# A change to a kernel

A Trainium2 kernel in raw Bass. Each change is traced through the code before it is run; then its result is given, and at the end why.

## The inputs

From the reference program:

~~~python
D_MODEL = 1024
BATCH = 1
SEQ = 512
DEPTH = 2
DEC_BATCH = 8
DEC_SEQ = 1
PAST_LEN = 4096
PAGE_SIZE = 128
N_MIXERS = 2
N_RET_LAYERS = (DEPTH + N_MIXERS - 1) // N_MIXERS
N_GDN_LAYERS = DEPTH // N_MIXERS
RET_HEADS = 4
RET_DK = D_MODEL // RET_HEADS
RET_DV = 2 * RET_DK
RET_IN = 2 * RET_HEADS * RET_DK + 2 * RET_HEADS * RET_DV
RET_CHUNK = 64
ROPE_BASE = 10000.0
GDN_HEADS = 8
GDN_DK = 128
GDN_DV = 128
GDN_QKV = GDN_HEADS * (2 * GDN_DK + GDN_DV)
GDN_IN = GDN_QKV + GDN_HEADS * GDN_DV + 2 * GDN_HEADS
CONV_W = 4
GDN_CHUNK = 64
D_FF = 2816
EPS = 1e-6
kernel_name = 'retention_gdn_macaron_decode_step'
_drawn_inputs = setup_inputs
def setup_inputs(seed: int = 0) -> dict:
    key = jax.random.key(seed)
    ks = jax.random.split(key, 17)
    f32 = jnp.float32
    def nrm(k, shape, scale):
        return jax.random.normal(k, shape, f32) * scale
    x_prompt = nrm(ks[0], (BATCH, SEQ, D_MODEL), 1.0)
    x_sample = nrm(ks[1], (DEC_BATCH, DEC_SEQ, D_MODEL), 1.0)
    state_ret = nrm(ks[2], (N_RET_LAYERS, DEC_BATCH, RET_HEADS, RET_DK, RET_DV), 1.0)
    state_gdn = nrm(ks[3], (N_GDN_LAYERS, DEC_BATCH, GDN_HEADS, GDN_DK, GDN_DV), 0.5)
    state_gdn_conv = nrm(ks[4], (N_GDN_LAYERS, DEC_BATCH, CONV_W - 1, GDN_QKV), 1.0)
    norm_g = 1.0 + nrm(ks[5], (DEPTH, 3, D_MODEL), 0.05)
    ffn_gu = nrm(ks[6], (DEPTH, 2, D_MODEL, 2 * D_FF), D_MODEL ** -0.5)
    ffn_down = nrm(ks[7], (DEPTH, 2, D_FF, D_MODEL), D_FF ** -0.5)
    ret_w_in = nrm(ks[8], (N_RET_LAYERS, D_MODEL, RET_IN), D_MODEL ** -0.5)
    ret_w_out = nrm(ks[9], (N_RET_LAYERS, RET_HEADS * RET_DV, D_MODEL), (RET_HEADS * RET_DV) ** -0.5)
    gdn_w_in = nrm(ks[10], (N_GDN_LAYERS, D_MODEL, GDN_IN), D_MODEL ** -0.5)
    gdn_conv_w = nrm(ks[11], (N_GDN_LAYERS, CONV_W, GDN_QKV), CONV_W ** -0.5)
    gdn_a_log = jnp.log(jax.random.uniform(ks[12], (N_GDN_LAYERS, GDN_HEADS), f32, 1.0, 16.0))
    dt = jnp.exp(jax.random.uniform(ks[13], (N_GDN_LAYERS, GDN_HEADS), f32, math.log(1e-3), math.log(1e-1)))
    gdn_dt_bias = dt + jnp.log(-jnp.expm1(-dt))
    gdn_norm_w = 1.0 + nrm(ks[14], (N_GDN_LAYERS, GDN_DV), 0.05)
    gdn_w_out = nrm(ks[15], (N_GDN_LAYERS, GDN_HEADS * GDN_DV, D_MODEL), (GDN_HEADS * GDN_DV) ** -0.5)
    final_g = 1.0 + nrm(ks[16], (D_MODEL,), 0.05)
    return {'x_prompt': x_prompt, 'x_sample': x_sample, 'state_ret': state_ret, 'state_gdn': state_gdn,
            'state_gdn_conv': state_gdn_conv, 'norm_g': norm_g, 'ffn_gu': ffn_gu, 'ffn_down': ffn_down,
            'ret_w_in': ret_w_in, 'ret_w_out': ret_w_out, 'gdn_w_in': gdn_w_in, 'gdn_conv_w': gdn_conv_w,
            'gdn_a_log': gdn_a_log, 'gdn_dt_bias': gdn_dt_bias, 'gdn_norm_w': gdn_norm_w,
            'gdn_w_out': gdn_w_out, 'final_g': final_g}
def setup_inputs(seed=0):
    import zlib
    import numpy as np
    out = dict(_drawn_inputs(seed))
    spreads = {}
    factors = {'gdn_norm_w': 2.707}
    for name, (base, spread) in spreads.items():
        noise = np.random.default_rng([zlib.crc32(name.encode()), seed]).standard_normal(out[name].shape)
        drawn = base * np.exp(spread * noise) if base else spread * noise
        out[name] = __import__('jax').numpy.asarray(drawn.astype(out[name].dtype))
    for name, factor in factors.items():
        out[name] = (out[name] * factor).astype(out[name].dtype)
    return out
~~~

## The kernel

This version passes the check below. Parts that the changes do not touch are left out, as marked.

~~~python
from contextlib import ExitStack
import concourse.bass as bass
from concourse import mybir
F32 = mybir.dt.float32
F32R = mybir.dt.float32r
ALU = mybir.AluOpType
ACT = mybir.ActivationFunctionType
P = 128
D, SEQ, DEC = 1024, 512, 8
KT = D // P
NTOK = SEQ + DEC
HALF = NTOK // 2
# ... lines 13 to 19 left out
LOW = 32
# ... lines 21 to 26 left out
    def did(self, name):
        assert self.names[self.seen % len(self.names)] == name, (name, self.names[self.seen % len(self.names)])
        self.seen += 1
        return 1
# ... lines 31 to 40 left out
GH, GG, GC, LV = 8, 4, 4, 6
# ... lines 42 to 49 left out
def pairs(before, level, late, samples=None, early={}, norm={}):
    out = []
    for p in range(2):
        both = (2 * p, 2 * p + 1)
        extra = lambda at_: norm.get(at_, "").split() if p else []
        out += extra("start")
        for i, group in enumerate(before):
            for c in both:
                out += [f"{n}.{c}" for n in group.split()]
                out += extra(f"before{i}.{c}")
        for l in range(1, LV + 1):
            for group in level:
                if group == "a" and l == LV:
                    out += extra("last level")
                for c in both:
                    out += [f"{n}{l - (n == 'b')}.{c}" for n in group.split() if not (l == 1 and n == "b")]
                    if group == "a" and l in early and c % 2 == 0:
                        out += [f"os{GC * p + b}" for b in early[l]]
            if samples and l in samples:
                out += [f"{n}{p}" for n in samples[l][0].split()]
                out += [f"{n}{GC * p + b}" for b in samples[l][1] for n in samples[l][2].split()]
            out += extra(f"level{l}")
        for group in late:
            for c in both:
                for n in group.split():
                    out += [f"{n}.{c}"] + extra(f"{n}.{c}")
    return " ".join(out)
# ... lines 77 to 80 left out
PRE_A = Steps("e na beta ebc cd kd ea")
TURN_AFTER = {n: n - 1 for n in range(1, 13)}
LENGTH_AFTER = {n: n - 2 for n in range(2, 10)}
SPREAD_AFTER = {12: [0], 13: [1, 2, 3], 14: [4, 5, 6, 7]}
GDN_T = Steps(" ".join([
    "ct", " ".join((f"cs{TURN_AFTER[n]} " if n in TURN_AFTER else "") + (f"ln{LENGTH_AFTER[n]} " if n in LENGTH_AFTER else "")
                   + " ".join(f"bc{m}" for m in SPREAD_AFTER.get(n, [])) for n in range(16)),
    pairs(["br kt vt kk", "qk mt"], ["b t", "a"], ["u wk", "w o s"],
          early={3: (0,), 5: (2,)}, samples={1: ("r", (), ""), 2: ("", (0, 1), "wr"), 3: ("", (1,), "os"), 4: ("", (2, 3), "wr"), 5: ("", (3,), "os")},
          norm={"before0.2": each(4, "nnA"), "last level": each(4, "nbA"), "w.2": "hu0", "s.2": "hu1", "w.3": "hu2"}),
# ... lines 91 to 101 stand in the diff
    pairs(["eb kb d1 kd vb", "d2", "mt"], ["b t"], ["u wk", "oc"],
          norm={"start": each(4, "sqA"), "before1.3": "sz rtA", "wk.2": "hiA0 hiA1"}),
    each(4, "sqB"), "rtB", each(4, "hiB")]))
GDN_P = Steps(" ".join([
    pairs(["n1"], ["l"], ["s2"], {2: ("", (0, 1), "se"), 4: ("", (2, 3), "se")})]))
class Phase:
    def __init__(self, kind, slots, units, cols, norm, index):
        self.per_slot, self.per_unit = max(slots, units) // slots, max(slots, units) // units
        self.kind, self.slots, self.units, self.cols, self.norm, self.index = kind, slots, units, cols, norm, index
    def slot_done(self, k):
# ... lines 112 to 144 left out
def build(nc, a, outs):
    with ExitStack() as ctx:
# ... lines 147 to 156 left out
        ident = sb("ident", [P, P])
        ones = sb("ones", [P, P])
# ... lines 159 to 162 left out
        sq = sb("sq", [P, 2, NTOK])
        rinv = sb("rinv", [P, NTOK])
        ps = ctx.enter_context(nc.psum_tensor("ps", [P, 8, 512], F32))
# ... lines 166 to 203 left out
        c_stored = sem("c_stored")
# ... lines 205 to 213 left out
        def heads(ap):
            return ap.rearrange("p (h o) -> p h o", o=1).broadcast_to([P, ap.shape[1], P])
        def every(ap):
            return ap.rearrange("p (o n) -> p o n", o=1).broadcast_to([P, GG, P])
        def blocks(ap, l, odd):
            return ap.rearrange("p (m two j) -> p m two j", two=2, j=2 ** l)[:, :, odd, :]
# ... lines 220 to 223 left out
        def spread(n):
            return gpick[:, n:n + 1].broadcast_to([LOW + GH, P])
        def by_two(bank):
            return ps[:, bank, :].rearrange("p (h n) -> p h n", h=2)
        def by_head(bank, n=P):
            return ps[:, bank, 0:GG * n].rearrange("p (h n) -> p h n", h=GG)
# ... lines 230 to 232 left out
        with ExitStack() as st:
# ... lines 234 to 257 left out
            with ExitStack() as scores:
                ktok = sb("ktok", [P, 4, RK], stack=scores)
                pt = sb("pt", [P, 1280], stack=scores)
            yl = sb("yl", [P, 4, NTOK], F32R, stack=st)
        with ExitStack() as st:
# ... lines 263 to 288 left out
            small = sb("small", [P, 7, 5, GH], stack=st)
# ... lines 290 to 306 left out
            with ExitStack() as sc:
                names = "d1 d2 eb kb kd vb m mt t1 la lb u".split()
                chain = [{n: sb(f"{n}_{x_}", [P, GG, P], stack=sc) for n in names} for x_ in range(2)]
                for ch in chain:
                    ch["dd"], ch["wk"] = ch["u"], ch["lb"]
        gsq, roots_o, rst_o = gk, gv[0:GH, 0, :], gyl[0:LOW + GH, 1, :]
        part = {"A": slice(0, 2 * P), "B": slice(2 * P, NTOK)}
        def weighed(b):
            return (sq[:, 0, 0:RV], sq[:, 1, 0:RV], ssq[:, 0:RV], spare[:] if b < RING else osum[:])[b % RING]
        def value_bank(b):
            return b if b < RING else 4 + b % 2
        wt = ssq[:, 0:GG * DEC].rearrange("p (h b) -> p h b", h=GG)
        dg = [sq[:, n, 0:GG * P].rearrange("p (h n) -> p h n", h=GG) for n in range(2)]
        ut, negup, biglo = (gcon[:, n * P:(n + 1) * P] for n in range(3))
# ... lines 321 to 333 left out
        def _(sp):
            sp.dma_start(ident[:], a["c_ident"]).then_inc(consts, 16)
# ... lines 336 to 394 left out
            for t0, t1 in Y_PARTS:
                sp.wait_ge(y_out, 2 * t1)
                for c in range(4):
                    sp.dma_start(outs[0][0, c * P:(c + 1) * P, t0 * P:t1 * P], y_tok[:, c, t0 * P:t1 * P]).then_inc(y_stored, 16)
# ... lines 399 to 401 left out
        def _(pool):
            nc.gpsimd.memset(ones[:], 1.0).then_inc(ones_set, 1)
            nc.gpsimd.memset(eps[:], EPS).then_inc(ones_set, 1)
            def sum_squares(m):
                if m:
                    pool.wait_ge(ssq_sum, m)
                for t in range(KT):
                    pool.wait_ge(x_sq, KT * m + t + 1)
                    if t == 0:
                        nc.gpsimd.tensor_copy(ssq[:], sq[:, t % 2, :]).then_inc(x_ssq, 1)
                    else:
                        pool.wait_ge(x_ssq, KT * m + t)
                        nc.gpsimd.tensor_tensor(ssq[:], ssq[:], sq[:, t % 2, :], ALU.add).then_inc(x_ssq, 1)
# ... lines 415 to 417 left out
            def ret_body(ph, h):
                def state(dram, b):
                    return dram[b, bass.ds(h, 1)].rearrange("h p t e -> p (h t) e")
                first = isinstance(h, int) and h == 0
# ... lines 422 to 436 left out
                for e in range(4):
                    pool.wait_ge(ret_a, RET_A(f"sq{e}", h))
# ... lines 439 to 474 left out
            def gdn_body(ph, g):
                T, V, A, Q = GDN_T, GDN_V, GDN_A, GDN_P
                h0 = g * GG
# ... lines 478 to 487 left out
                pool.wait_ge(gdn_a, A("cse2", g))
                cols = lambda o: o.rearrange("j (y n) -> j y n", y=3)[:, :, h0 * P:(h0 + GG) * P]
                pool.dma_start(cols(outs[4][0, 0]), c_out[0:3]).then_inc(c_stored, 16)
                for b in range(DEC):
                    pool.dma_start(cols(outs[7][0, b]), c_out[4 + 4 * b:7 + 4 * b]).then_inc(c_stored, 16)
                add = lambda o, i0, i1, op: nc.gpsimd.tensor_tensor(o, i0, i1, op)
                for p in range(2):
                    both = [(2 * p + x_, chain[x_]) for x_ in range(2)]
# ... lines 496 to 498 left out
                    for c, ch in both:
                        pool.wait_ge(gdn_v, V(f"dd.{c}", g))
                        if p == 0:
                            pool.wait_ge(c_stored, 144 * (g + 1))
                        add(ch["d1"][:], ch["dd"][:], every(biglo), ALU.add).then_inc(gdn_p, Q.did(f"n1.{c}"))
                    for l in range(1, LV + 1):
                        for c, ch in both:
                            if l < 3:
                                pool.wait_ge(gdn_v, V(f"m0.{c}" if l == 2 else f"L.{c}", g))
                            if l > 2:
                                pool.wait_ge(gdn_t, T(f"t{l - 2}.{c}", g))
                            add(ch["lb" if l % 2 else "la"][:], ch["d1"][:], every(levels[l]), ALU.mult).then_inc(gdn_p, Q.did(f"l{l}.{c}"))
                        if l in (2, 4):
                            for b in range(GC * p + l - 2, GC * p + l):
# ... lines 513 to 515 left out
                                add(mine, mine, heads(eab[:, 0, h0:h0 + GG, b]), ALU.mult).then_inc(gdn_p, Q.did(f"se{b}"))
                    for c, ch in both:
                        pool.wait_ge(gdn_v, V("s0" if c == 0 else f"S.{c - 1}", g))
                        add(gs2[:], gs[:], heads(cdrep[:, c, h0:h0 + GG]), ALU.mult).then_inc(gdn_p, Q.did(f"s2.{c}"))
                    for b in range(GC * p, GC * p + GC):
                        pool.wait_ge(gdn_v, V(f"sn{b}", g))
# ... lines 522 to 528 left out
                pool.wait_ge(gdn_v, V("S.3", g))
                pool.dma_start(outs[3][0, 0, h0:h0 + GG].rearrange("h p e -> p h e"), gs[:]).then_inc(gs_stored, 16)
# ... lines 531 to 556 left out
        def _(pe):
            pe.wait_ge(consts, 48)
            nc.tensor.transpose(ps[:, 7, 0:56], gain_rows[:, :], ident[0:56, 0:56]).then_inc(gains_turned, 1)
            pe.wait_ge(x_landed, 32)
            for t in range(KT):
# ... lines 562 to 568 left out
                nc.tensor.transpose(ps[:, b + 1, 0:DEC], xin_s[:, t * P:(t + 1) * P],
                                    ident[0:DEC, 0:DEC]).then_inc(parts_done, 1)
# ... lines 571 to 589 left out
            def ret_body(ph, h):
                def slot(j):
                    pe.wait_ge(w_low, ph.slot0 + RET_SLOTS * h + j + 1)
                first = isinstance(h, int) and h == 0
                for j in range(4):
                    if first and j == 0:
# ... lines 596 to 602 left out
                if first:
                    pe.wait_ge(ssq_root, ph.norm)
# ... lines 605 to 613 left out
                def turn_k(c, name):
                    for n in range(2):
                        for t in range(2):
                            m_ = nc.tensor.transpose(ps[:, 7, (2 * n + t) * P:(2 * n + t + 1) * P],
                                                     rk[:, t, (c + n) * P:(c + n + 1) * P], ident[:])
                    m_.then_inc(ret_t, RET_T.did(name))
                def turn_v(c):
                    for e in range(4):
                        m_ = nc.tensor.transpose(ps[:, 4 + c, e * P:(e + 1) * P], rv[:, e, c * P:(c + 1) * P], ident[:])
# ... lines 623 to 634 left out
                for e in range(4):
                    m_ = nc.tensor.transpose(ps[0:DEC, 7, e * P:(e + 1) * P], rv[:, e, SEQ:NTOK], ident[:])
                m_.then_inc(ret_t, RET_T.did("vs"))
                pe.wait_ge(ret_a, RET_A("vs", h))
                def value(b):
# ... lines 640 to 645 left out
                    both = pick[:, b:b + 1].broadcast_to([LOW + DEC, P])
                    nc.tensor.matmul(ps[:, value_bank(b), :], both, vst[:], start=True, stop=True)\
                        .then_inc(ret_t, RET_T.did(f"b{b}"))
                for e in range(4):
                    for jb in range(4):
                        m_ = nc.tensor.matmul(ps[:, 4 + e, jb * P:SEQ], vtok[:, jb, e * P:(e + 1) * P],
                                              pt[:, off[jb]:off[jb] + SEQ - P * jb], start=jb == 0, stop=jb == 3)
# ... lines 653 to 656 left out
                for t in range(2):
                    pe.wait_ge(ret_a, RET_A(f"sq{t}", h))
# ... lines 659 to 664 left out
                nc.tensor.matmul(ps[:, 6, :], ones[:], osum[:], start=True, stop=True).then_inc(ret_t, RET_T.did("n"))
                def query(b):
# ... lines 667 to 669 left out
                    for e in range(4):
                        m_ = nc.tensor.matmul(ps[:, 7, e * DEC + b:e * DEC + b + 1], weighed(b)[:, e * P:(e + 1) * P],
                                              ones[:, 0:1], start=True, stop=True)
# ... lines 673 to 675 left out
                for g in range(4):
# ... lines 677 to 703 left out
                    else:
# ... lines 705 to 707 left out
                        for e in range(4):
                            m_ = nc.tensor.matmul(ps[:, 6, 0:DEC], ones[:], osq_s[:, e, :], start=e == 0, stop=e == 3)
# ... lines 710 to 726 left out
            def first_units(ph, paired):
                pe.wait_ge(w_low, ph.slot0 + 1)
                for t in range(KT):
                    if t == 3:
                        norm_sum(ph.norm - 1)
                    pe.wait_ge(x_low, KT * (ph.norm - 1) + t + 1)
# ... lines 733 to 748 left out
            def gdn_pre(ph):
                pe.wait_ge(pre_landed, 112)
                nc.tensor.transpose(ps[:, 4, 0:96], conv_rows[:, :], ident[0:96, 0:96]).then_inc(pre_t, PRE_T.did("cw"))
# ... lines 752 to 757 left out
            def gdn_pre_after(n):
                if n == 2:
                    pe.wait_ge(pre_v, PRE_V("bf", 0))
                    pe.wait_ge(gdn_a, GDN_A("ctc", 0))
                    for c, at_ in enumerate((0, P, 2 * P, 3 * P, NTOK - P)):
                        m_ = nc.tensor.transpose(ps[:, 6, c * 16:(c + 1) * 16], ba_rows[:, at_:at_ + P], ident[0:2 * GH, 0:2 * GH])
                    m_.then_inc(pre_t, PRE_T.did("tb"))
                if n == 5:
                    pe.wait_ge(pre_v, PRE_V("a", 0))
                    a_tok = small[:, 5, 0:4, :].rearrange("p c h -> p (c h)")
                    nc.tensor.matmul(ps[:, 6, 128:160], ut, a_tok, start=True, stop=True).then_inc(pre_t, PRE_T.did("bcol"))
                    nc.tensor.matmul(ps[:, 6, 160:192], ones[:], a_tok, start=True, stop=True).then_inc(pre_t, PRE_T.did("blast"))
                if n == 8:
                    pe.wait_ge(pre_v, PRE_V("smb", 0))
                    nc.tensor.matmul(ps[:, 6, 256:384], ones[:], sm[:].rearrange("p a h b -> p (a h b)"), start=True, stop=True)\
                        .then_inc(pre_t, PRE_T.did("smp"))
            def gdn_body(ph, g):
                T, V, A, Q = GDN_T, GDN_V, GDN_A, GDN_P
                h0 = g * GG
                def v(name):
                    pe.wait_ge(gdn_v, V(name, g))
                def act_(name):
                    pe.wait_ge(gdn_a, A(name, g))
                def did(m_, name):
                    m_.then_inc(gdn_t, T.did(name))
                def turn(n):
                    v(f"ux{n}")
                    if n in (4, 8):
                        act_(f"cse{n // 4 - 1}")
                    did(nc.tensor.transpose(ps[0:TAIL, 7, (n % 4) * P:(n % 4 + 1) * P], uu[:, n % 2, SEQ:U_LEN], ident[:]), f"cs{n}")
                def lengths(n):
                    act_(f"sq{n}")
# ... lines 790 to 792 left out
                    for h in range(2):
                        m_ = nc.tensor.matmul(ps[0:GH, 4 + h, 0:HALF], gather(n), sq[:, n % 2, h * HALF:(h + 1) * HALF],
                                              start=n == 0, stop=n == 7)
                    did(m_, f"ln{n}")
                def spread_out(n):
                    if n == 0:
                        v("rl")
                    if n == 1:
                        act_("cse2")
# ... lines 802 to 807 left out
                if g == 0:
                    pe.wait_ge(ssq_root, ph.norm)
# ... lines 810 to 812 left out
                for n in range(12):
                    m_ = nc.tensor.transpose(ps[:, 6, n * 24:(n + 1) * 24], c_in[:, n // 4, (n % 4) * P:(n % 4 + 1) * P], ident[0:24, 0:24])
# ... lines 815 to 835 left out
                    nc.tensor.matmul(o, hi_w, gyh[:, t, at_], start=t == 0, stop=False)
                    nc.tensor.matmul(o, hi_w, gyl[:, t, at_], start=False, stop=False)
                    return nc.tensor.matmul(o, lo_w, gyh[:, t, at_], start=False, stop=t == GG - 1)
                def first_half(n):
                    if n % 4 == 0:
                        pe.wait_ge(w_low, ph.slot0 + GDN_SLOTS * g + 8 + n // 4 + 1)
                    if n == 0:
                        v("loA1")
                    if n >= 2:
                        v(f"xa{n - 2}")
# ... lines 846 to 851 stand in the diff
                    if l == 1:
                        if step == 0:
                            v("pt.1" if p == 0 else "pt.3")
                        for b in (GC * p + step,) if step < 2 else (GC * p + 2, GC * p + 3):
                            pe.wait_ge(g_landed[b % RING], 32 * g + 16 * p + 16)
                            for h in range(GG):
                                m_ = nc.tensor.matmul(ps[:, 1, h * GC + b % GC:h * GC + b % GC + 1], g_ring[:, b % RING, h, :],
                                                      gk[:, h, SEQ + b:SEQ + b + 1], start=True, stop=True)
                        if step == 2:
# ... lines 861 to 868 stand in the diff
                            for h in range(GG):
                                m_ = nc.tensor.matmul(ps[:, 5 - 4 * (b % 2), h:h + 1], g_ring[:, b % RING, h, :],
                                                      gq[:, h, SEQ + b:SEQ + b + 1], start=True, stop=True)
                            did(m_, f"os{b}")
                for p in range(2):
                    both = [(2 * p + x_, 4 - 4 * x_, chain[x_]) for x_ in range(2)]
                    if p:
                        v("S.1")
                        act_("oc.1")
                    for c, bb, ch in both:
                        at_ = slice(c * P, (c + 1) * P)
# ... lines 880 to 887 stand in the diff
                            did(m_, f"{name}.{c}")
                        if c == 3:
                            v("ssA")
                        for h in range(GG):
                            m_ = nc.tensor.matmul(ps[:, bb + 3, h * P:(h + 1) * P], gk[:, h, at_], gk[:, h, at_], start=True, stop=True)
                        did(m_, f"kk.{c}")
                        if c == 2:
                            for h in range(GG):
                                act_(f"sqA{h}")
                                did(nc.tensor.matmul(ps[0:GH, 3, part["A"]], gather(h), gsq[:, h, part["A"]], start=h == 0, stop=h == GG - 1),
                                    f"nnA{h}")
                    for c, bb, ch in both:
                        at_ = slice(c * P, (c + 1) * P)
                        act_(f"kd.{c}")
# ... lines 902 to 904 left out
                        act_(f"vb.{c}")
                        v(f"m0.{c}")
                        for h in range(GG):
                            m_ = nc.tensor.transpose(ps[:, bb + 2, h * P:(h + 1) * P], ch["m"][:, h, :], ident[:])
                        did(m_, f"mt.{c}")
                    def four(bank, left, right, name):
                        for h in range(GG):
                            m_ = nc.tensor.matmul(ps[:, bank, h * P:(h + 1) * P], left[:, h, :], right[:, h, :], start=True, stop=True)
                        did(m_, name)
                    for l in range(1, LV + 1):
                        for c, bb, ch in both:
                            pe.wait_ge(gdn_p, Q(f"l{l}.{c}", g))
                            if l == 1:
                                act_(f"mt.{c}")
                            else:
                                v(f"a{l - 1}.{c}")
                                for h in range(GG):
                                    m_ = nc.tensor.transpose(ps[:, bb + 2, h * P:(h + 1) * P], ch["mt"][:, h, :], ident[:])
                                did(m_, f"b{l - 1}.{c}")
                                act_(f"t{l - 1}.{c}")
                            four(bb + 3, ch["lb" if l % 2 else "la"], ch["mt"], f"t{l}.{c}")
                        sample_step(p, l, 0)
                        if p and l == LV:
                            v("oz7")
                            v("rlA")
                            for h in range(GG):
                                did(nc.tensor.matmul(ps[:, 5 - 4 * (h // 2), (h % 2) * 2 * P:(h % 2 + 1) * 2 * P], spread(h), rst_o[:, part["A"]],
                                                     start=True, stop=True), f"nbA{h}")
                        for c, bb, ch in both:
                            act_(f"t{l}.{c}")
                            if l == 1:
                                v(f"dd.{c}")
# ... lines 937 to 943 stand in the diff
                        v(f"oz{GC * p + GC - 1}")
                        if p:
                            v(f"yA{c - 2}")
                        four(bb + 1, ch["mt"], ch["vb"], f"u.{c}")
                        act_(f"t{LV}.{c}")
                        four(bb + 3, ch["kb"], ch["mt"], f"wk.{c}")
                    for c, bb, ch in both:
                        act_(f"wk.{c}")
                        v("s0" if c == 0 else f"S.{c - 1}")
                        four(bb, ch["wk"], gs, f"w.{c}")
                        if p:
                            first_half(2 * (c - 2))
                        act_(f"u.{c}")
                        v(f"W.{c}")
                        v(f"qd.{c}")
# ... lines 959 to 963 left out
                        four(bb + 2, ch["kd"], ch["u"], f"s.{c}")
                        if c == 2:
                            act_("wk.3")
# ... lines 967 to 969 left out
                for h in range(GG):
                    act_(f"sqB{h}")
                    if h == 0:
                        v("W.2")
# ... lines 974 to 977 left out
                v("W.3")
                v("S.2")
# ... lines 980 to 994 left out
            for ph in phases:
# ... lines 996 to 1004 left out
                if ph.kind == "gate_up":
                    def body(i, last):
                        for s in range(2):
                            k = ph.slot0 + 2 * i + s
                            pe.wait_ge(w_low, k + 1)
                            if isinstance(i, int) and i == 0 and s == 0:
                                for t in range(KT):
                                    if t == (3 if ph.index else KT - 1):
                                        norm_sum(ph.norm)
                                    pe.wait_ge(x_low, KT * ph.norm + t + 1)
# ... lines 1015 to 1027 left out
                if ph.kind == "down":
                    pe.wait_ge(h_low, FT * (ph.index + 1))
                    def body(i, last):
# ... lines 1031 to 1040 left out
            for t in range(KT):
# ... lines 1042 to 1045 left out
                for c in range(4):
                    nc.tensor.transpose(ps[:, b, c * P:(c + 1) * P], yy[:, t, c * P:(c + 1) * P], ident[:])
                nc.tensor.transpose(ps[0:DEC, b + 1, 0:P], yy[:, t, SEQ:NTOK], ident[:]).then_inc(y_turned, 1)
        @block.scalar
        def _(act):
# ... lines 1051 to 1055 left out
            def scaled(m, t, q, initial=True):
# ... lines 1057 to 1061 left out
                nc.scalar.activation(sq[:, q, :], x[:, t, :], ACT.Square).then_inc(x_sq, 1)
# ... lines 1063 to 1071 left out
            def ret_body(ph, h, last):
                def split_next(j):
                    if not (last and j == RET_SLOTS - 1 and not ph.next_cols):
                        cols = ph.next_cols if last and j == RET_SLOTS - 1 else ph.cols
                        split(ph, ph.slot0 + RET_SLOTS * h + j + 1, (j + 1) % 2, cols,
                              ph.part0 + RET_UNITS * h + RET_SLOT_DONE[j])
                first = isinstance(h, int) and h == 0
                for j in range(4):
                    split_next(j)
                    if first and j == 0:
                        root_of(ph.norm - 1)
# ... lines 1083 to 1093 left out
                if first:
                    act.wait_ge(vst_zero, 1)
                nc.scalar.activation(vst[0:DEC, :], ps[0:DEC, 7, :], ACT.Copy).then_inc(ret_a, RET_A.did("vs"))
                for e in range(4):
# ... lines 1098 to 1101 left out
                    nc.scalar.activation(osq[:, e % 2, :], ps[:, 4 + e, :], ACT.Square).then_inc(ret_a, RET_A.did(f"sq{e}"))
                split_next(4)
                if not first:
# ... lines 1105 to 1126 left out
                for n in range(KT):
                    if n == 3:
                        split_next(7)
                    if last:
                        act.wait_ge(acc_free, ph.unit0 + RET_UNITS * h + 12 + n + 1)
                        scaled(ph.norm, n, n % 2, False)
            def gdn_pre_after(n):
                if n == 2:
                    act.wait_ge(pre_v, PRE_V("m", 0))
                    nc.scalar.activation(small[:, 1], small[:, 1], ACT.Exp).then_inc(pre_a, PRE_A.did("e"))
                    nc.scalar.activation(a_log[:], a_log[:], ACT.Exp).then_inc(pre_a, PRE_A.did("na"))
                    nc.scalar.activation(small[:, 6], ba[:, :, 0:GH], ACT.Sigmoid).then_inc(pre_a, PRE_A.did("beta"))
                if n == 6:
# ... lines 1140 to 1143 left out
                    nc.scalar.activation(small[:, 4, 4, :], small[:, 5, 4, :], ACT.Exp).then_inc(pre_a, PRE_A.did("ea"))
            def gdn_body(ph, g, last):
                T, V, A, Q = GDN_T, GDN_V, GDN_A, GDN_P
                def split_next(j):
                    cols = ph.next_cols if last and j == GDN_SLOTS - 1 else ph.cols
                    split(ph, ph.slot0 + GDN_SLOTS * g + j + 1, (j + 1) % 2, cols, ph.part0 + GDN_UNITS * g + GDN_SLOT_DONE[j])
                def t_(name):
                    act.wait_ge(gdn_t, T(name, g))
                def v(name):
                    act.wait_ge(gdn_v, V(name, g))
                t_("ct")
                nc.scalar.activation(c_old[:], ps[:, 6, 0:12 * 3 * DEC], ACT.Copy).then_inc(gdn_a, A.did("ctc"))
                for n in range(12):
# ... lines 1157 to 1164 left out
                    if n in (4, 8, 11):
                        y_ = min(n // 4 - 1, 2) if n < 11 else 2
                        t_(f"cs{4 * y_ + 3}")
                        if g and y_ == 0:
                            act.wait_ge(c_stored, 144 * g)
                        nc.scalar.activation(c_out[:, y_, :], ps[0:TAIL, 7, :], ACT.Copy).then_inc(gdn_a, A.did(f"cse{y_}"))
                    if n < 8:
                        if n == 0:
                            act.wait_ge(x_ssq, KT * ph.norm)
                        if n >= 2:
                            t_(f"ln{n - 2}")
                        act.wait_ge(gdn_a, A(f"si{n}", g))
                        nc.scalar.activation(sq[:, n % 2, :], dst[:, n % 4, :], ACT.Square).then_inc(gdn_a, A.did(f"sq{n}"))
                    if n == 9:
                        t_("ln7")
# ... lines 1180 to 1184 left out
                def square(h, name):
                    nc.scalar.activation(gsq[:, h, part[name]], gq[:, h, part[name]], ACT.Square).then_inc(gdn_a, A.did(f"sq{name}{h}"))
# ... lines 1187 to 1189 left out
                for p in range(2):
                    both = [(2 * p + x_, 4 - 4 * x_, chain[x_]) for x_ in range(2)]
                    if p:
                        act.wait_ge(gdn_a, A("oc.1", g))
                        t_("vt.1")
                        for h in range(GG):
                            square(h, "A")
                    def copy(dst, bank, name, f_=ACT.Copy):
                        nc.scalar.activation(dst, by_head(bank), f_).then_inc(gdn_a, A.did(name))
                    def by_column(dst, bank, column, name):
                        for h in range(GG):
                            m_ = nc.scalar.activation(dst[:, h, :], by_head(bank)[:, h, :], ACT.Copy, scale=column(g * GG + h))
# ... lines 1202 to 1227 left out
                    for l in range(1, LV + 1):
                        for c, bb, ch in both:
# ... lines 1230 to 1234 left out
                            nc.scalar.activation(blocks(flat(ch["t1"]), l, 1), blocks(ps[:, bb + 3, :], l, 1), ACT.Copy).then_inc(gdn_a, A.did(f"t{l}.{c}"))
# ... lines 1236 to 1264 left out
            for ph in phases:
# ... lines 1266 to 1290 left out
                if ph.kind == "down":
                    def body(i, last):
                        for q in range(2):
# ... lines 1294 to 1301 left out
                            nc.scalar.activation(xh[:, t, :], x[:, t, :], ACT.Copy,
                                                 scale=gains[:, bass.ds(KT * ph.norm + t, 1)]).then_inc(x_high, 1)
                            act.wait_ge(x_ssq, KT * ph.norm + t - 1)
                            act.sem_inc(act_held, 1)
                            nc.scalar.activation(sq[:, q, :], x[:, t, :], ACT.Square).then_inc(x_sq, 1)
# ... lines 1307 to 1313 left out
        def _(dve):
# ... lines 1315 to 1336 left out
            def ret_body(ph, h, last):
# ... lines 1338 to 1345 left out
                first = isinstance(h, int) and h == 0
                V, A, T = RET_V, RET_A, RET_T
                for j, (dst, scale, name) in enumerate(((rq, 1.0, "q"), (rk, RET_SCALE, "k"))):
                    split_next(j)
                    if first and j == 0:
                        dve.wait_ge(ssq_root, ph.norm)
                        nc.vector.reciprocal(rinv[:], rinv[:]).then_inc(ssq_inv, 1)
                        dve.wait_ge(ssq_inv, ph.norm)
# ... lines 1354 to 1377 left out
                nc.vector.tensor_tensor(pt[:, 0:512], ps[:, 4, :], head_c[:, 0:512], ALU.mult).then_inc(ret_v, V.did("pt0"))
                dve.wait_ge(ret_t, T("p1", h))
                nc.vector.tensor_tensor(pt[:, 512:896], ps[:, 5, 0:384], head_c[:, 0:384], ALU.mult).then_inc(ret_v, V.did("pt1"))
                dve.wait_ge(ret_t, T("p23", h))
                nc.vector.tensor_tensor(pt[:, 896:1152], ps[:, 6, 0:256], head_c[:, 0:256], ALU.mult)
                nc.vector.tensor_tensor(pt[:, 1152:1280], ps[:, 6, 256:384], head_c[:, 0:128], ALU.mult).then_inc(ret_v, V.did("pt23"))
# ... lines 1384 to 1429 left out
                for g in range(4):
                    dve.wait_ge(ret_v, V("ro", h))
                    nc.vector.tensor_tensor(ro[:, g, :], ro[:, g, :], rinv_o[:], ALU.mult).then_inc(ret_v, V.did(f"on{g}"))
                    if g == 3:
# ... lines 1434 to 1440 left out
                        nc.vector.tensor_tensor(o_s[:], o_s[:], rinv_s[:].rearrange("p (e b) -> p e b", e=1).broadcast_to([P, 4, DEC]),
# ... lines 1442 to 1461 left out
                for n in range(KT):
# ... lines 1463 to 1467 left out
                    if last:
                        scaled_low(ph.norm, n)
# ... lines 1470 to 1473 left out
            def gdn_pre(ph):
                dve.wait_ge(pre_landed, 112)
                own = gains[:, KT * (ph.norm - 1):KT * ph.norm].rearrange("p (t o) -> p t o", o=1)
                pre_did(nc.vector.tensor_tensor(wba[:], wba[:], own.broadcast_to([P, KT, 2 * GH]), ALU.mult), "wg")
# ... lines 1478 to 1480 left out
                dve.wait_ge(ssq_root, ph.norm)
                nc.vector.reciprocal(rinv[:], rinv[:]).then_inc(ssq_inv, 1)
                dve.wait_ge(ssq_inv, ph.norm)
            def gdn_pre_after(n):
                did, v = pre_did, pre_own
                each_block = lambda t: t[:].rearrange("p (o h) -> p o h", o=1).broadcast_to([P, 5, GH])
                y_, e_, z_, w_, p_, a_ = (small[:, i] for i in range(6))
# ... lines 1488 to 1531 left out
                if n == 7:
                    dve.wait_ge(pre_a, PRE_A("ea", 0))
                    did(nc.vector.tensor_tensor(bebcol[:], ebcol[:], small[:, 6, 0:4, :], ALU.mult), "beb")
                    for i, src, name in ((0, small[:, 4, 4, :], "sma"), (1, small[:, 6, 4, :], "smb")):
                        did(nc.vector.tensor_tensor(sm[:, i], src.rearrange("p (h o) -> p h o", o=1).broadcast_to([P, GH, DEC]),
                                                    smask.rearrange("p (o b) -> p o b", o=1).broadcast_to([P, GH, DEC]), ALU.mult), name)
# ... lines 1538 to 1541 left out
            def gdn_body(ph, g, last):
                T, V, A, Q = GDN_T, GDN_V, GDN_A, GDN_P
                h0 = g * GG
                def split_next(j):
                    cols = ph.next_cols if last and j == GDN_SLOTS - 1 else ph.cols
                    split(ph, ph.slot0 + GDN_SLOTS * g + j + 1, (j + 1) % 2, cols)
                def t_(name):
                    dve.wait_ge(gdn_t, T(name, g))
                def v(name):
                    dve.wait_ge(gdn_v, V(name, g))
                def act_(name):
                    dve.wait_ge(gdn_a, A(name, g))
                def did(m_, name):
                    m_.then_inc(gdn_v, V.did(name))
# ... lines 1556 to 1562 left out
                for n in range(12):
# ... lines 1564 to 1566 left out
                    if n >= 2:
                        t_(f"cs{n - 2}")
# ... lines 1569 to 1574 left out
                    if n == 0:
                        act_("ctc")
# ... lines 1577 to 1579 left out
                    w_ = lambda j: conv_w[:, j, (n // 4) * GH + h0 + n % 4:(n // 4) * GH + h0 + n % 4 + 1]
                    c_ = cv[:, n % 2, :]
                    if n >= 2:
                        act_(f"si{n - 2}")
# ... lines 1584 to 1589 left out
                    if n == 10:
                        act_("rt")
# ... lines 1592 to 1600 left out
                for n in range(3):
# ... lines 1602 to 1604 left out
                    for m in SPREAD_AFTER.get(12 + n, []):
                        t_(f"bc{m}")
# ... lines 1607 to 1609 left out
                def sample_step(p, l):
                    tt = nc.vector.tensor_tensor
                    first = GC * p
                    if l == 1:
                        t_(f"r{p}")
                        w_, at_ = wt[:, :, first:first + GC], slice(first, first + GC)
                        r_ = ps[:, 1, 0:GG * GC].rearrange("p (h b) -> p h b", h=GG)
                        did(tt(w_, r_, eab[:, 0, h0:h0 + GG, at_], ALU.mult), f"wa{p}")
                        v(f"wa{p}")
                        did(tt(w_, gv[:, :, SEQ + first:SEQ + first + GC], w_, ALU.subtract), f"wb{p}")
                        v(f"wb{p}")
                        did(tt(w_, w_, eab[:, 1, h0:h0 + GG, at_], ALU.mult), f"wc{p}")
                        v(f"wc{p}")
# ... lines 1623 to 1628 stand in the diff
                            did(tt(g_ring[:, b % RING], g_ring[:, b % RING], dg[b % 2], ALU.add), f"sn{b}")
                    if l in (3, 5):
# ... lines 1631 to 1641 stand in the diff
                def inverse_split(name):
                    hi_, lo_ = rst_o[0:GH, part[name]], rst_o[LOW:LOW + GH, part[name]]
                    v(f"rn{name}")
                    dve.wait_ge(rst_zero, 3 * g + (2 if name == "A" else 3))
                    did(nc.vector.tensor_copy(hi_, roots_o[:, part[name]]), f"rh{name}")
                    v(f"rh{name}")
                    did(nc.vector.tensor_tensor(lo_, roots_o[:, part[name]], hi_.bitcast(F32), ALU.subtract), f"rl{name}")
                def out_add(n):
                    t_(f"hu{n}")
                    xt = x[:, n, part["A"]]
                    did(nc.vector.tensor_tensor(xt, ps[:, 7 - 4 * (n % 2), 0:2 * P], xt, ALU.add), f"xa{n}")
                v("dq7")
                for p in range(2):
                    both = [(2 * p + x_, 4 - 4 * x_, chain[x_]) for x_ in range(2)]
# ... lines 1656 to 1672 stand in the diff
                        if c == 2:
                            t_("nnA3")
                            did(nc.vector.tensor_copy(roots_o[:, part["A"]], ps[0:GH, 3, part["A"]]), "ssA")
                    for c, bb, ch in both:
                        t_(f"kk.{c}")
                        act_(f"d1.{c}")
                        for h in range(GG):
                            m_ = nc.vector.scalar_tensor_tensor(ch["d1"][:, h, :], by_head(bb + 3)[:, h, :], small[:, 6, c, h0 + h:h0 + h + 1],
                                                                ch["d1"][:, h, :], ALU.mult, ALU.mult)
                        did(m_, f"L.{c}")
                        v(f"L.{c}")
                        did(tt(ch["la"][:], ch["d1"][:], every(levels[0]), ALU.mult), f"l0.{c}")
                        v(f"l0.{c}")
                        did(tt(ch["m"][:], every(ident[:]), ch["la"][:], ALU.subtract), f"m0.{c}")
                    for c, bb, ch in both:
                        t_(f"qk.{c}")
                        act_(f"d2.{c}")
                        did(tt(ch["d2"][:], by_head(bb + 1), ch["d2"][:], ALU.mult), f"pt.{c}")
                        act_(f"eb.{c}")
                        did(tt(ch["eb"][:], gq[:, :, c * P:(c + 1) * P], ch["eb"][:], ALU.mult), f"qd.{c}")
                    if p == 0:
                        split_next(8)
                    for l in range(1, LV + 1):
                        if p and l == LV:
                            for n in range(2):
                                mine = gq[:, 2 * n:2 * n + 2, part["A"]]
                                t_(f"nbA{2 * n + 1}")
                                did(nc.vector.scalar_tensor_tensor(mine, mine, norm_w[:, 0:1], by_two(5 - 4 * n), ALU.mult, ALU.mult), f"yA{n}")
                        for c, bb, ch in both:
                            t_(f"a{l}.{c}")
                            act_(f"mt.{c}" if l == 1 else f"t{l}.{c}")
                            v(f"m0.{c}" if l == 1 else f"a{l - 1}.{c}")
                            mine = blocks(flat(ch["mt"]), l, 1)
                            did(tt(mine, mine, blocks(ps[:, bb, :], l, 1), ALU.subtract), f"a{l}.{c}")
# ... lines 1707 to 1711 left out
                        if p and l == LV:
                            act_("sz")
                            for n in range(2):
                                mine = gq[:, 2 * n:2 * n + 2, part["A"]]
                                v(f"yA{n}")
                                did(tt(mine, mine, gz[:, 2 * n:2 * n + 2, part["A"]], ALU.mult), f"yzA{n}")
                            for n in range(2):
                                both_ = slice(2 * n, 2 * n + 2)
                                act_(f"hiA{n}")
                                t_("nbA3")
                                did(tt(gyl[:, both_, part["A"]], gq[:, both_, part["A"]], gyh[:, both_, part["A"]].bitcast(F32), ALU.subtract), f"loA{n}")
                    for c, bb, ch in both:
                        t_(f"w.{c}")
                        act_(f"u.{c}")
                        did(tt(ch["u"][:], ch["u"][:], by_head(bb), ALU.subtract), f"W.{c}")
                        if c == 3:
                            out_add(1)
                        t_(f"s.{c}")
                        dve.wait_ge(gdn_p, Q(f"s2.{c}", g))
                        did(tt(gs[:], gs2[:], by_head(bb + 2), ALU.add), f"S.{c}")
# ... lines 1732 to 1739 left out
                for h in range(GG):
                    t_(f"nbB{h}")
# ... lines 1742 to 1747 left out
                    for low in ((), (0,), (1,), (2, 3))[h]:
                        act_(f"hiB{low}")
                        if low == 0:
                            t_("nbB3")
                        did(nc.vector.tensor_tensor(gyl[:, low, part["B"]], gq[:, low, part["B"]], gyh[:, low, part["B"]].bitcast(F32), ALU.subtract),
                            f"loB{low}")
                for n in range(KT):
# ... lines 1755 to 1759 left out
                    if last:
                        scaled_low(ph.norm, n)
# ... lines 1762 to 1770 left out
            for ph in phases:
# ... lines 1772 to 1780 left out
                if ph.kind == "gate_up":
                    def body(i, last):
                        for s in range(2):
                            k = ph.slot0 + 2 * i + s
                            cols = ph.next_cols if last and s == 1 else ph.cols
                            split(ph, k + 1, (s + 1) % 2, cols)
                            if isinstance(i, int) and i == 0 and s == 0:
                                dve.wait_ge(ssq_root, ph.norm + 1)
                                nc.vector.reciprocal(rinv[:], rinv[:]).then_inc(ssq_inv, 1)
                                dve.wait_ge(ssq_inv, ph.norm + 1)
# ... lines 1791 to 1795 left out
                            for g, t_ in ((0, gate), (1, up)):
                                dve.wait_ge(parts_done, ph.unit_done(ph.unit0 + 2 * j + g))
                                nc.vector.tensor_tensor(halves(t_[:]), pair(g), halves(rinv[:]), ALU.mult).then_inc(acc_free, 1)
# ... lines 1799 to 1804 left out
                if ph.kind == "down":
                    def body(i, last):
                        for q in range(2):
                            for s in range(2):
                                k = ph.slot0 + 4 * i + 2 * q + s
                                cols = ph.next_cols if last and q == 1 and s == 1 else ph.cols
# ... lines 1811 to 1817 left out
                            scaled_low(ph.norm, t)
# ... lines 1819 to 1883 left out
~~~

## The check

Each version is built for the chip and then run in the instruction-level simulator with its race detector on. The run must end, and the outputs must be finite and agree with the reference within bounds. A version can fail by a data race, a semaphore race, a deadlock, NaN or inf, wrong values, a read of memory that it has not written, or a refusal by the build. The simulator fills memory that was never written with NaN and refuses most reads of bytes that still belong to an earlier tile.

## Change 1, to the kernel above

~~~diff
--- before.py
+++ after.py
@@ -91,11 +91,11 @@
     "hu3 hu4", each(4, "nnB"), "hu5 hu6 hu7", each(4, "nbB")]))
 GDN_V = Steps(" ".join([
     "uz s0", each(11, "ux", "ca", "cb", "cc", "cd"), "ri rh rl ux11 ca11 cb11 cc11 cd11", each(8, "dq"),
-    pairs(["aut", "dd n2", "L l0 m0", "pt qd"], ["a"], ["W S"],
-          {1: ("wa wb wc", (0, 1), "dg"), 2: ("", (0, 1), "kw sn"), 3: ("", (0, 1, 2, 3), "oz"), 4: ("", (2, 3), "kw sn"),
+    pairs(["dd n2", "L l0 m0", "pt qd"], ["a"], ["W S"],
+          {1: ("wa wb wc", (), ""), 2: ("", (0, 1), "kw sn"), 3: ("", (0, 1), "oz"), 4: ("", (2, 3), "kw sn"),
            5: ("", (2, 3), "oz")},
-          norm={"before1.2": "ssA", "level4": "rnA", "level5": "rhA rlA", "last level": "yA0 yA1", "level6": "yzA0 yzA1 loA0 loA1",
-                "S.2": "xa0", "W.3": "xa1", "S.3": "xa2"}).replace("oz2 oz3", "dg2 dg3", 1).replace("oz6 oz7", "dg6 dg7", 1),
+          norm={"before0.2": "ssA", "level4": "rnA", "level5": "rhA rlA", "last level": "yA0 yA1", "level6": "yzA0 yzA1 loA0 loA1",
+                "S.2": "xa0", "W.3": "xa1", "S.3": "xa2"}),
     "xa3 xa4 rnB rhB rlB xa5 xa6 yB0 yzB0 yB1 yzB1 xa7 loB0 yB2 yzB2 loB1 yB3 yzB3 loB2 loB3"]))
 GDN_A = Steps(" ".join([
     "ctc", each(4, "si", "sq"), "si4 cse0 sq4 si5 sq5 si6 sq6 si7 sq7 si8 cse1 si9 rt si10 si11 cse2",
@@ -846,6 +846,10 @@
                     for t in range(GG):
                         m_ = out_part(n, "A", t)
                     did(m_, f"hu{n}")
+                def rows_of(bank, column, right, name):
+                    for h in range(GG):
+                        m_ = nc.tensor.matmul(ps[:, bank, h * P:(h + 1) * P], column(h).broadcast_to([P, P]), right, start=True, stop=True)
+                    did(m_, name)
                 v("dq7")
                 act_("si11")
                 def sample_step(p, l, step):
@@ -861,8 +865,8 @@
                             did(m_, f"r{p}")
                     if l in (2, 4) and step == 2:
                         for b in range(GC * p + l - 2, GC * p + l):
-                            v(f"dg{b}")
-                            did(nc.tensor.matmul(ps[:, 5 - 4 * (b % 2), :], ones[:], sq[:, b % 2, 0:GG * P], start=True, stop=True), f"wr{b}")
+                            v(f"wc{p}" if l == 2 else f"oz{b - 2}")
+                            rows_of(5 - 4 * (b % 2), lambda h: wt[:, h, b:b + 1], ident[:], f"wr{b}")
                     if l in (3, 5) and step:
                         for b in (GC * p + l - 4 + step,):
                             v(f"sn{b}")
@@ -880,8 +884,7 @@
                         if p == 0 and c == 1:
                             unit(15)
                             pe.wait_ge(acc_free, ph.unit0 + GDN_UNITS * g + 16)
-                        v(f"aut.{c}")
-                        did(nc.tensor.matmul(ps[:, bb, :], ones[:], ch["t1"][:].rearrange("p h n -> p (h n)"), start=True, stop=True), f"br.{c}")
+                        rows_of(bb, lambda h: small[:, 5, c, h0 + h:h0 + h + 1], ut, f"br.{c}")
                         for n, src, name in ((1, gk, "kt"), (2, gv, "vt")):
                             for h in range(GG):
                                 m_ = nc.tensor.transpose(ps[:, bb + n, h * P:(h + 1) * P], src[:, h, at_], ident[:])
@@ -937,7 +940,10 @@
                                 act_(f"eb.{c}")
                             else:
                                 act_(f"b{l - 1}.{c}")
-                            four(bb, ch["m"], ch["t1"], f"a{l}.{c}")
+                            for h in range(GG):
+                                m_ = nc.tensor.matmul(blocks(ps[:, bb, h * P:(h + 1) * P], l, 1), ch["m"][:, h, :], blocks(ch["t1"][:, h, :], l, 1),
+                                                      start=True, stop=True)
+                            did(m_, f"a{l}.{c}")
                             sample_step(p, l, 1 + c % 2)
                     for c, bb, ch in both:
                         v(f"a{LV}.{c}")
@@ -1623,6 +1629,8 @@
                     if l in (2, 4):
                         for b in range(first + l - 2, first + l):
                             t_(f"wr{b}")
+                            if l == 4:
+                                v(f"sn{b - 2}")
                             did(tt(dg[b % 2], by_head(5 - 4 * (b % 2)), heads(gk[:, :, SEQ + b]), ALU.mult), f"kw{b}")
                             dve.wait_ge(gdn_p, Q(f"se{b}", g))
                             v(f"kw{b}")
@@ -1631,11 +1639,6 @@
                         for b in range(first + l - 3, first + l - 1):
                             t_(f"os{b}")
                             did(nc.vector.tensor_copy(gq[:, :, SEQ + b], ps[:, 5 - 4 * (b % 2), 0:GG]), f"oz{b}")
-                    if l in (1, 3):
-                        if l == 3:
-                            v(f"sn{first + 1}")
-                        for b in range(first + l - 1, first + l + 1):
-                            did(tt(dg[b % 2], every(ident[:]), heads(wt[:, :, b]), ALU.mult), f"dg{b}")
                 def inverse(name):
                     act_(f"rt{name}")
                     did(nc.vector.reciprocal(roots_o[:, part[name]], roots_o[:, part[name]]), f"rn{name}")
@@ -1656,17 +1659,12 @@
                     tt = nc.vector.tensor_tensor
                     hs = lambda t, c: heads(t[:, c, h0:h0 + GG])
                     for c, bb, ch in both:
-                        if p:
-                            t_(f"s.{c - 2}")
-                            v(f"S.{c - 2}")
-                        else:
-                            dve.wait_ge(c_stored, 144 * (g + 1))
-                            act_("cse2")
-                        did(tt(ch["t1"][:], every(ut), heads(small[:, 5, c, h0:h0 + GG]), ALU.mult), f"aut.{c}")
-                    for c, bb, ch in both:
                         if p == 0 and c == 1:
                             gate_unit(3)
                         t_(f"br.{c}")
+                        if c == 0:
+                            dve.wait_ge(c_stored, 144 * (g + 1))
+                            act_("cse2")
                         did(tt(ch["dd"][:], by_head(bb), hs(bcol, c), ALU.subtract), f"dd.{c}")
                         v(f"dd.{c}")
                         did(tt(ch["d2"][:], ch["dd"][:], every(negup), ALU.add), f"n2.{c}")
~~~

### Trace

1. Hunks in order.
   - `GDN_V`: `aut` group dropped, `dg` names dropped, level 3 carries only `oz` for samples 0 and 1, and `ssA` moves from `before1.2` to `before0.2`.
   - PE `rows_of`: four matmuls per bank with a [P,1] column broadcast to [P,P] as stationary operand.
   - PE `wr{b}`: reads `wt` (in `ssq`) and `ident` instead of `sq`; banks 5 and 1; waits `wc{p}` or `oz{b-2}`.
   - PE `br.{c}`: reads `small[:, 5, c]` and `ut`; banks 4 and 0; the `aut` wait goes.
   - PE `a{l}.{c}`: moving and output operands become the odd blocks only.
   - DVE level 4: `v(sn{b-2})` is added before `kw{b}`.
   - DVE: the `dg` writes go.
   - DVE: the `aut` writes go with their waits; `c_stored` and `cse2` waits move in front of `dd.0`.

2. Step order against `did`. For p=1 the list gives `dd.2 n2.2`, then the extra `ssA`, then `dd.3 n2.3`. The code emits `ssA` under `if c == 2:` after the dd/n2 pair of the same loop, so the assertion agrees. Level 1 samples give `wa wb wc` and no `b` names. Level 2 gives `kw0 sn0 kw1 sn1`, level 3 `oz0 oz1`, level 4 `kw2 sn2 kw3 sn3`, level 5 `oz2 oz3`. The loops `range(first + l - 2, first + l)` and `range(first + l - 3, first + l - 1)` produce exactly those. `GDN_T` keeps its names and the PE order is unchanged.

3. Values of `rows_of`. A matmul gives `lhsT.T @ rhs`. For `br`, out[i,j] = sum over k of small[k]*ut[k,j], which equals the old `ones.T @ (ut*small)`. For `wr`, out[i,j] = sum of wt[k]*ident[k,j] = wt[j], the old diagonal result. A stationary operand with step 0 already occurs as `spread(n)` and `pick[:, b:b+1].broadcast_to(...)`, so the form builds. Both operands are in SBUF; `ssq` already serves as stationary beside `ones` in `weighed`. Four `start=True` matmuls in one bank clear bits and not data (the Trainium skill, PSUM page), and their columns h*P..h*P+127 are disjoint.

4. Who writes `small[:, 5, c]` before PE reads it? The `bcol` matmul reads the same bytes after `PRE_V("a", 0)`, and PE also waits `v("dq7")`, later in DVE order than all `gdn_pre_after` work. `ut` is a loaded constant used by `bcol`. These reads have their producer.

5. Does `br.0` lose protection for its banks? Removed: PE's indirect wait on `cse2`. `kk.0` writes bank 7, which ACT reads for `cse2` (`ps[0:TAIL, 7, :]`). PE has already done `act_("cse2")` in `spread_out(1)`, so that ACT read of bank 7 is over, and `v("dq7")` covers the spreads there. Banks 4 to 6 hold lengths and spreads, whose last DVE reader is covered by `v("dq7")`. Bank 0 for `br.1` follows `pe.wait_ge(acc_free, ph.unit0 + GDN_UNITS * g + 16)`.

6. p=1: `br.2` goes to bank 4 and `br.3` to bank 0. PE first does `v("S.1")` and `act_("oc.1")`. `S.1` comes after `W.0`, `W.1` and `t_("s.1")`, so both banks have been read out. `dd.2` writes `u` of chain 0, last read by PE `s.0`; `t_("br.2")` is reached only after `S.1`, hence after `s.0` completed. `dd.3` over chain 1's `u` and `n2` over `d2` (read by `o`, issued before `s`) follow in the same way. The removed `s.{c-2}` and `S.{c-2}` waits are therefore replaced.

7. Chain memory against `c_out`: could anything write a chain tile before `c_stored` reaches 144*(g+1)? DVE's first write is now `dd.0`, behind that wait; `n2`, `L` and the rest are later on DVE. Pool's `d1` write has its own `pool.wait_ge(c_stored, ...)`. ACT's first chain write is `eb.0`, and its waits are left out. Of DVE's waits in front of `dd.0` only `br.0` concerns bank 4, so an ACT read of that bank in the passing code must have been ordered by waiting on `dd.0` or later; otherwise two readers would collide in a bank. That assumes `eb` reads the `br` bank, which PE's paired waits `v("dd")` and `act_("eb")` before `a1` support. Under that reading ACT stays behind `c_stored`. This is an inference, not a printed line.

8. `t1`. Formerly `aut` filled it whole; now even blocks may never be written. ACT writes `blocks(flat(ch["t1"]), l, 1)` and the new moving operand is `blocks(ch["t1"][:, h, :], l, 1)`. At l=1, j=2: columns 2,3,6,7 and so on, 32 runs of 2. At l=3, j=8: 8 runs of 8. At l=6, j=64, one run, columns 64..127 per head. Since 2j divides 128, the per-head blocks coincide with the flat ones over 512 columns. PE waits `act_(f"t{l}.{c}")`, so every byte read was just written and no NaN enters.

9. Output of `a{l}`: DVE reads `blocks(ps[:, bb, :], l, 1)`, exactly the columns written. Old `br` values in even columns are unread; `w.{c}` later overwrites the whole bank. At most 64 output columns per head lie in one bank, and fp32 output is legal.

10. Sample banks. `wr0` in bank 5 needs `pt.0` done: `v("pt.1")` at level 1 is later. `wr1` in bank 1 overwrites `r0`, last read by `wa0`; `v("wc0")` covers it and supplies `wt`. At level 4, `wr2` waits `oz0` and `wr3` waits `oz1`, the last readers of banks 5 and 1, since `os0` and `os1` were issued at level 3. For p=1: `wc1`, then `oz4` and `oz5`, which imply `wc1`. No cycle: `oz0` needs `os0`, issued before the level-4 wait.

11. `dg` reuse. `kw2` overwrites `dg[0]` read by `sn0`: `v(sn0)`. `kw3`: `v(sn1)`. `kw4` at p=1: `oz2` and `oz3` waited on `os2` and `os3`, which waited on `sn2` and `sn3`. First use, `kw0`: `sq` was last read by `ln` matmuls, earlier on PE than `wr0`, whose completion DVE awaits. MATMULs complete in program order by the Trainium skill's TensorE page.

12. `wt` now has PE readers. `wa1` writes columns 4..7, separate from 0..3. In g=1, `wa0` waits `r0` of that g, after g=0's `wr` reads. Pool's later `ssq` write comes through ACT squares and `acc_free`, behind `kw7`.

13. Weighing: values, step lists, bank order and initialised reads all close. The riskiest new access is the partial `t1` read, closed by ACT's odd-block write at the same level; second is `br.0` issued without DVE's gate, closed by `act_("cse2")` and `v("dq7")`. The residual risk is the unseen ACT wait before `eb.0`. The forecast is that the version passes.

Verdict before the run: it passes the check (chance of passing: 86 in 100).

### Result

The version passed the check. It also gave the right result on a Trainium2 chip.

## Why change 1 passed

A near version read memory that it had not written, or went out of bounds:

~~~text
RuntimeError: Attempt to read data for sbuf tensor t1_0 (id: 95) accessed memory that's potentially conflicting with
  - c_in (line 148, 
~~~

From that version to this one:

~~~diff
--- before.py
+++ after.py
@@ -941,5 +941,8 @@
                             else:
                                 act_(f"b{l - 1}.{c}")
-                            four(bb, ch["m"], ch["t1"], f"a{l}.{c}")
+                            for h in range(GG):
+                                m_ = nc.tensor.matmul(blocks(ps[:, bb, h * P:(h + 1) * P], l, 1), ch["m"][:, h, :], blocks(ch["t1"][:, h, :], l, 1),
+                                                      start=True, stop=True)
+                            did(m_, f"a{l}.{c}")
                             sample_step(p, l, 1 + c % 2)
                     for c, bb, ch in both:
~~~

The weak place is `t1`. The removed `aut.{c}` instruction wrote all 128 columns of `ch["t1"]` for each head. In the printed lines the only writer left is ACT's `blocks(flat(ch["t1"]), l, 1)`, which writes just the odd blocks of level `l`. At `l = 1` these are columns 2, 3, 6, 7 and so on, 64 of 128 per head.

The version holds because the moving operand became `blocks(ch["t1"][:, h, :], l, 1)`. PE first waits on `act_(f"t{l}.{c}")`, so it reads exactly what ACT has just written. The output `blocks(ps[:, bb, h * P:(h + 1) * P], l, 1)` is the set of columns that DVE subtracts.

The near version kept `four(bb, ch["m"], ch["t1"], ...)`, which reads the whole tile. Its message names `t1_0` and memory potentially conflicting with `c_in`. The read is likely chain 0's `a1.0`, whose even blocks nobody had written under the name `t1_0`. The rule comes from the check and the message: most reads of bytes that still belong to an earlier tile are refused.

DVE never used the even-column products, since it reads only odd blocks. Whether the near version would give wrong values on a chip is not run. The passing version's correct chip result is reported separately from its simulator pass.

The trace in hindsight. Step 8 decided it, with step 9 for the output side: 32 runs of 2 at level 1, 8 runs of 8 at level 3 and one run of 64 at level 6 recount correctly. Step 7 rested on ACT's left-out waits before `eb.0`, and said so. Step 5's account of banks 4 to 6, step 4's placement of the preparation work and step 12's path to Pool's later `ssq` write also lean partly on left-out lines. The pass shows that the checker found no race there, and the chip's right result is consistent with that. The broadcast stationary operands built and gave right values, as step 3 said they would.

To carry over. When a change removes an instruction that filled a whole tile, list which columns the remaining writers cover, and check that every remaining read names only those columns, even where the extra results are discarded.
